# A change to a kernel

A Trainium2 kernel in raw Bass. Each change is traced through the code before it is run; then its result is given, and at the end why.

## The inputs

From the reference program:

~~~python
D_MODEL = 1024
BATCH = 1
SEQ = 256
DEPTH = 2
GRID_W = 64
CTX_LEN = 256
N_MOD = 9
D_FF = 2816
RMS_EPS = 1e-6
NEG_INF = -1e30
ROPE_THETA = 10000.0
N_MIX_GROUPS = 4
GROUP_W = D_MODEL // N_MIX_GROUPS
MIX_W = N_MIX_GROUPS * GROUP_W
MLA_HEADS = 4
MLA_NOPE = 64
MLA_ROPE = 32
MLA_V = GROUP_W // MLA_HEADS
MLA_Q_LORA = 256
MLA_KV_LORA = 128
MLA_QBLK = 128
NAT_HEADS = 4
NAT_HD = GROUP_W // NAT_HEADS
NAT_KR = 8
NAT_KC = 16
GDN_HEADS = 4
GDN_DK = 64
GDN_DV = GROUP_W // GDN_HEADS
GDN_CHUNK = 64
SSM_HEADS = 4
SSM_P = GROUP_W // SSM_HEADS
SSM_GROUPS = 2
SSM_STATE = 128
SSM_CHUNK = 128
CONV_K = 5
MLA_COLS = MLA_Q_LORA + MLA_KV_LORA + MLA_ROPE
NAT_COLS = 3 * GROUP_W
GDN_QK = GDN_HEADS * GDN_DK
GDN_QKV = 2 * GDN_QK + GDN_HEADS * GDN_DV
GDN_COLS = GDN_QKV + GROUP_W + 4 * GDN_HEADS
SSM_XBC = GROUP_W + 2 * SSM_GROUPS * SSM_STATE
SSM_COLS = GROUP_W + SSM_XBC + 2 * SSM_HEADS
IN_COLS = MLA_COLS + NAT_COLS + GDN_COLS + SSM_COLS
~~~

The reference program's inputs, by name, type and shape:

~~~text
x: float32 [1, 256, 1024]
c: float32 [1, 1024]
ctx: float32 [1, 256, 1024]
c_ctx: float32 [1024]
w_mod: float32 [2, 1024, 9216]
b_mod: float32 [2, 9216]
norm_g: float32 [2, 6, 1024]
ffn1_w1: float32 [2, 1024, 2816]
ffn1_w3: float32 [2, 1024, 2816]
ffn1_w2: float32 [2, 2816, 1024]
ffn2_w1: float32 [2, 1024, 2816]
ffn2_w3: float32 [2, 1024, 2816]
ffn2_w2: float32 [2, 2816, 1024]
w_in: float32 [2, 1024, 3256]
w_out: float32 [2, 1024, 1024]
mla_gq: float32 [2, 256]
mla_gkv: float32 [2, 128]
mla_wuq: float32 [2, 256, 384]
mla_wukv: float32 [2, 128, 512]
mla_gout: float32 [2, 256]
nat_rpb: float32 [2, 4, 15, 31]
nat_gout: float32 [2, 256]
gdn_conv_w: float32 [2, 5, 768]
gdn_a_log: float32 [2, 2, 4]
gdn_dt_bias: float32 [2, 2, 4]
gdn_gnorm: float32 [2, 64]
ssm_conv_w: float32 [2, 5, 768]
ssm_conv_b: float32 [2, 768]
ssm_a_log: float32 [2, 2, 4]
ssm_dt_bias: float32 [2, 2, 4]
ssm_d: float32 [2, 4]
ssm_gnorm: float32 [2, 256]
~~~

## The kernel

This version passes the check below. Parts that the changes do not touch are left out, as marked.

~~~python
from contextlib import ExitStack
import numpy as np
import concourse.bass as bass
from concourse import mybir
F32 = mybir.dt.float32
F32R = mybir.dt.float32r
ALU = mybir.AluOpType
ACT = mybir.ActivationFunctionType
AX = mybir.AxisListType.X
P = 128
RING = 4
SLOT = 8 * 272
# ... lines 13 to 15 left out
C_IDENT, C_ONES, C_TRI, C_NEG, C_HALF, C_NATM = 0, 128, 256, 512, 768, 896
# ... lines 17 to 30 left out
    first = np.clip(q - window // 2, 0, grid_w - window)
# ... lines 32 to 54 left out
def trunk(nc, out, consts, x, c, ctx, c_ctx, w_mod, b_mod, norm_g, ffn1_w1, ffn1_w3, ffn1_w2,
# ... lines 56 to 58 left out
    LAYERS, D, _ = w_in.shape
    KC = D // P
    FF = ffn1_w1.shape[2]
    FB = FF // P
    LAT, CTX = x.shape[1], ctx.shape[1]
    T = LAT + CTX
    HALF = CTX
    assert LAT == CTX == 256 and D == 1024 and FF == 2816
    NMOD = w_mod.shape[2] // D
# ... lines 68 to 72 left out
    HB = FB // PARTS
    MOD_PIECES = NMOD * D // 256
    IN_PIECES = [(1184, 256), (1440, 256), (1696, 256), (1952, 272), (2224, 256), (2480, 256), (2736, 256),
# ... lines 76 to 93 stand in the diff
        def sb(name, shape):
            return es.enter_context(nc.sbuf_tensor(name, shape, F32))
        arena_at = -(-nc.sbuf_base // 32) * 32
        arena = sb("arena", [P, ARENA])
        cst = sb("cst", [P, C_END])
        xT = sb("xT", [P, KC, T])
        uT = sb("uT", [P, KC, T])
# ... lines 101 to 110 stand in the diff
        gates = sb("gates", [P, 12, NT, 16])
        small = sb("small", [P, 64])
        mlaw = sb("mlaw", [P, 2 * 384 + 512])
        ps = [es.enter_context(nc.psum_tensor(f"bank{b}", [P, 512], F32)) for b in range(8)]
        sems = {}
        def sem(name):
            if name not in sems:
                sems[name] = es.enter_context(nc.semaphore(name))
            return sems[name]
        ident = cst[:, C_IDENT:C_IDENT + P]
# ... lines 121 to 126 left out
        def view(at, *shape, parts=slice(0, P)):
            n = int(np.prod(shape))
            v = arena[parts, at:at + n]
            if len(shape) == 1:
                return v
            names = "abcd"[:len(shape)]
            return v.rearrange(f"p ({' '.join(names)}) -> p {' '.join(names)}",
                               **{k: s for k, s in zip(names, shape)})
# ... lines 135 to 140 left out
        silu_t = view(27648, 2, T)
# ... lines 142 to 148 stand in the diff
        dtr = view(8256, NT, 8)
# ... lines 150 to 196 left out
        def rows(w):
            return w.rearrange("(k p) n -> p k n", p=P)
        weights_landed = [sem(f"weights_landed{s}") for s in range(RING)]
        met = sem("met")
        def landed(eng, n0, j, turns=0):
            eng.wait_ge(weights_landed[(n0 + j) % RING], 32 * ((n0 + j) // RING + 1) + 32 * turns)
        def over_pieces(eng, count, body, peel=0, last=1):
            turns = (count - last) // RING
            for p in range(peel * RING):
                body(p // RING, p % RING, p)
            with eng.Fori(peel, turns) as turn:
                for j in range(RING):
                    body(turn, j, None)
            for p in range(turns * RING, count):
                body(turns, p - turns * RING, p)
        def meeting(eng):
            count = [0]
            def meet():
                count[0] += 1
                eng.drain().then_inc(met, 1)
                eng.wait_ge(met, 4 * count[0])
            return meet
        def linked(eng, s):
            count = [0]
            def link(ins):
                count[0] += 1
                ins.then_inc(s, 1)
                eng.wait_ge(s, count[0])
            return link
        pieces_done = sem("pieces_done")
# ... lines 227 to 233 stand in the diff
        x_ready, x_squared, x_scaled = sem("x_ready"), sem("x_squared"), sem("x_scaled")
        u_dve, u_act = sem("u_dve"), sem("u_act")
# ... lines 236 to 259 left out
        def att_units(l):
            tiles = range(NT) if l < LAYERS - 1 else (2, 3)
            return [(mx, t, h) for mx in range(2) for t in tiles for h in range(NH)]
# ... lines 263 to 266 left out
        def y_before(l, j):
# ... lines 268 to 276 stand in the diff
            def piece(n, turn, srcs):
                if n >= RING:
                    before = SPLITS_BEFORE[n - RING]
                    if before is None:
                        sp.wait_ge(pieces_done, n - RING + 1 + RING * turn)
                    else:
                        sp.wait_ge(wl_ready, before + 1 + RING * turn)
                for dst, src in srcs:
                    sp.dma_start(dst, src).then_inc(weights_landed[n % RING], 16)
            def cols(n, k, w):
                return ring[:, n % RING, 0:k * w].rearrange("p (k w) -> p k w", k=k)
            def stage(n0, count, srcs):
                for j in range(RING):
                    piece(n0 + j, 0, srcs(j, n0 + j))
                whole = count // RING
                if whole > 1:
                    with sp.Fori(0, whole - 1) as turn:
                        for j in range(RING, 2 * RING):
# ... lines 295 to 305 stand in the diff
                    return [(dst[:, i], w[:, :, bass.ds(p * P + part * HB * P, P)])
                            for i, w in enumerate((w1, w3))]
                return srcs
            def down_srcs(w2, part):
                def srcs(p, n):
                    dst = cols(n, HB, P)
                    return [(dst[:, a:b, :], w2[:, part * HB + a:part * HB + b, bass.ds(p * P, P)])
                            for a, b in ((0, 6), (6, HB))]
                return srcs
            def ffn(l, f, w1, w3, w2):
                for part in range(PARTS):
                    stage(FIRST_PIECE[f"up{part}", l, f], HB, up_srcs(rows(w1[l]), rows(w3[l]), part))
                    stage(FIRST_PIECE[f"down{part}", l, f], KC, down_srcs(rows(w2[l]), part))
            sp.dma_start(cst[:, :], consts[:, :]).then_inc(params_in, 16)
            for t in range(NT):
                src = (ctx if t < 2 else x)[0, (t % 2) * P:(t % 2 + 1) * P, :]
                sp.dma_start(xin[:, t, :], src).then_inc(params_in, 16)
# ... lines 323 to 325 left out
            for l in range(LAYERS):
# ... lines 327 to 339 left out
                for at, gp, sp_ in ((0, gdn_dt_bias, ssm_dt_bias), (16, gdn_a_log, ssm_a_log)):
                    for kind, par in enumerate((gp, sp_)):
                        dst = gpar[:, l, at:at + 16].rearrange("p (d k h) -> p d k h", d=2, k=2)[:, :, kind, :]
                        rows_of.append((dst, par[l].partition_broadcast(P)))
                rows_of.append((gpar[:, l, 32:36], ssm_d[l].partition_broadcast(P)))
                for dst, src in rows_of:
# ... lines 346 to 354 stand in the diff
                    dst = cols(n, KC, w)
                    piece(n, 0, [(dst[:, h:h + 4, :], wi[:, h:h + 4, c0:c0 + w]) for h in (0, 4)])
# ... lines 357 to 361 left out
                    with nc.allow_non_contiguous_dma(reason="Toeplitz expansion of the window bias"):
                        for t in range(2):
                            for rq in range(2):
                                for h in range(NH):
                                    at = ((l * NH + h) * 15 + 7 - (2 * t + rq)) * 31 + 15 - (RW - 1)
# ... lines 367 to 377 stand in the diff
        @block.tensor
        def _(pe):
            meet = meeting(pe)
            def landed(n, turn=0):
                pe.wait_ge(weights_landed[n % RING], 32 * (n // RING + 1) + 32 * turn)
            def setup():
# ... lines 384 to 389 left out
                pe.transpose(ps[1][:, 0:16], crow[0:16, :], ident[0:16, 0:16]).then_inc(setup_t, 1)
                for m in range(KC):
                    if m >= 6:
                        pe.wait_ge(setup_copied, m - 5)
                    for t in range(NT):
# ... lines 395 to 422 stand in the diff
                for m in range(blocks):
# ... lines 424 to 437 stand in the diff
                pe.matmul(bank, w_hi, x_lo, start=False, stop=False)
                return pe.matmul(bank, w_lo, x_hi, start=False, stop=last)
            def ffn(l, f, hs):
                t0 = HALF * hs[0]
                i = 2 * l + f
                y0 = y_before(l, 2 * f)
                for part in range(PARTS):
                    u, d = FIRST_PIECE[f"up{part}", l, f], FIRST_PIECE[f"down{part}", l, f]
                    g0 = FB * i + HB * part
                    def up(turn, j, p):
                        b = (u + j) % 2
                        pe.wait_ge(wl_ready, SPLITS_BEFORE[u] + j + 1 + turn * RING)
                        pe.wait_ge(gated, g0 + j - 1 + GATE_CREDIT + turn * RING)
# ... lines 451 to 459 left out
                    def down(turn, j, p):
                        b = (d + j) % 2
                        pe.wait_ge(wl_ready, SPLITS_BEFORE[d] + j + 1 + turn * RING)
                        pe.wait_ge(y_copied, y0 + KC * part + j - 1 + Y_CREDIT + turn * RING)
                        for k in range(HB):
                            if j == 0:
                                pe.wait_ge(hl_ready, g0 + k + 1 + GATE_CREDIT)
# ... lines 467 to 469 left out
                        last.then_inc(pieces_done, 1)
                    over_pieces(pe, KC, down)
            def proj(l):
                n0 = FIRST_PIECE["in", l]
                pe.wait_ge(u_dve, 8 * (3 * l + 2))
                pe.wait_ge(u_act, 8 * (3 * l + 2))
                piece = None
                for n, (kind, j, c0, w, _) in enumerate(UNITS):
# ... lines 478 to 494 left out
                    last.then_inc(proj_ready, 1)
# ... lines 496 to 505 stand in the diff
                for h in range(NH):
                    for k in range(2):
# ... lines 508 to 513 stand in the diff
                wv = mlaw[:, 768:1280].rearrange("p (h n) -> p h n", h=NH)[:, :, 64:128]
# ... lines 515 to 527 left out
            def attention(l):
# ... lines 529 to 560 left out
                def weigh(u):
# ... lines 562 to 566 left out
                    for b in range(keys(t)):
# ... lines 568 to 573 stand in the diff
                    if 1 <= u <= len(units):
# ... lines 575 to 580 stand in the diff
                        last = pe.transpose(ps[b][:, t * P:(t + 1) * P],
# ... lines 582 to 591 stand in the diff
                    for d in range(2):
                        pe.matmul(ps[7][:, t * 16 + d * 8:t * 16 + d * 8 + 8], tri(d),
                                  g[:, t, d * 8:d * 8 + 8], start=True, stop=True)
# ... lines 595 to 600 stand in the diff
                    if n >= 2:
# ... lines 602 to 720 left out
            def out_proj(l, hs):
                t0 = HALF * hs[0]
                for j in range(OUT_PIECES):
                    n = FIRST_PIECE["out", l] + j
                    landed(n)
                    w = ring[:, n % RING, 0:2048].rearrange("p (k n) -> p k n", k=KC)
                    for b in range(2):
                        m = 2 * j + b
                        pe.wait_ge(y_copied, y_before(l, 1) + m - 1 + Y_CREDIT)
                        for k in range(KC):
                            last = pe.matmul(ps[Y_BANKS[m % 2]][:, t0:T], w[:, k, b * P:(b + 1) * P],
                                             uT[:, k, t0:T], start=k == 0, stop=k == KC - 1)
                        last.then_inc(y_mixed, 1)
                    pe.drain().then_inc(pieces_done, 1)
            def store():
                pe.wait_ge(x_ready, 8 * 3 * LAYERS)
                for t in range(2):
                    for i in range(2):
                        for m in range(4):
                            last = pe.transpose(ps[2 * t + i][:, m * P:(m + 1) * P],
                                                xT[:, 4 * i + m, CTX + t * P:CTX + (t + 1) * P], ident)
# ... lines 742 to 754 stand in the diff
                attention(l)
# ... lines 756 to 759 left out
                meet()
# ... lines 761 to 771 stand in the diff
            meet = meeting(act)
            link = linked(act, sem("act_link"))
            A = nc.scalar.activation
            def setup():
# ... lines 776 to 783 left out
                for m in range(KC):
                    act.wait_ge(setup_t, 3 + m)
# ... lines 786 to 799 stand in the diff
                A(wh[:, n % 2, 0:floats], ring[:, n % RING, 0:floats], ACT.Copy).then_inc(wh_ready, 1)
# ... lines 801 to 807 stand in the diff
                    if p:
# ... lines 809 to 827 stand in the diff
                for part in range(PARTS):
                    u, d = FIRST_PIECE[f"up{part}", l, f], FIRST_PIECE[f"down{part}", l, f]
                    g0 = FB * i + HB * part
                    def up(turn, j, p):
# ... lines 832 to 835 left out
                        act.wait_ge(w1_done, g0 + j + 1 + turn * RING)
                        act.wait_ge(hl_ready, g0 + j - 1 + GATE_CREDIT + turn * RING)
                        A(silu_t[:, j % 2, t0:T], ps[2 * (j % 2)][:, t0:T], ACT.Silu).then_inc(silu_done, 1)
                        act.wait_ge(gated, g0 + j + 1 + GATE_CREDIT + turn * RING)
                        A(hh[:, bass.ds(turn * RING + j, 1), t0:T], silu_t[:, j % 2, t0:T].unsqueeze(1),
                          ACT.Copy).then_inc(hh_ready, 1)
# ... lines 842 to 848 left out
            def proj(l):
                for n, (kind, j, c0, w, (to, b)) in enumerate(UNITS):
# ... lines 851 to 860 left out
                    else:
                        dst = {"zgG": zgG, "zgS": zgS, "dtr": dtr, "natv": natv}[to][:, b, :]
                        src = bank[:, 0:w]
                    A(dst, src, ACT.Copy, scale=scale).then_inc(proj_copied, 1)
                for b in range(12):
                    act.wait_ge(conv_done, 12 * l + b + 1)
                    bias = prm[:, l, 180 + b - 6:181 + b - 6] if b >= 6 else 0.0
                    A(convT[:, b, :], convT[:, b, :], ACT.Silu, bias=bias)
# ... lines 869 to 880 stand in the diff
                act.wait_ge(sem("mla_v"), l + 1)
                for t in range(NT):
                    A(mlav[:, t, :], ps[t // 2][:, (t % 2) * 256:(t % 2) * 256 + 256], ACT.Copy
                      ).then_inc(sem("mla_v_copied"), 1)
# ... lines 885 to 890 stand in the diff
                    if u >= 2:
                        act.wait_ge(sem("att_turned"), u0 + u - 1)
                    if u >= 4:
# ... lines 894 to 899 stand in the diff
                t0 = HALF * halves(l, True)[0]
                for b in range(4):
# ... lines 902 to 908 stand in the diff
                    A(qksq[:, b, :], ps[b][:, :], ACT.Sqrt, bias=epsc[:, 1:2] if b < 2 else epsc[:, 0:1],
                      scale=grow).then_inc(sem("qk_std"), 1)
                act.wait_ge(sem("gate_abs"), l + 1)
                A(gates[:, 2], gates[:, 1], ACT.Exp, scale=-1.0)
# ... lines 913 to 920 stand in the diff
                    A(dst[:, :, (n % 2) * P:(n % 2 + 1) * P],
                      ps[4 + n % 2][:, :].rearrange("p (t n) -> p t n", t=NT), ACT.Copy
                      ).then_inc(sem("tm_copied"), 1)
            def exps(bank, dst, t, d, kind, s):
                for h in range(NH):
                    c0 = d * 8 + kind * 4 + h
                    last = A(dst[:, d, h * P:(h + 1) * P], bank[:, h * P:(h + 1) * P], ACT.Exp,
                             bias=gates[:, 1, t, c0:c0 + 1])
                last.then_inc(s, 1)
            def invert(l):
                for t in range(NT):
# ... lines 932 to 937 left out
                    for s in range(1, N_LEVELS):
                        c0 = w0 * N_LEVELS + 2 * s
                        for d in range(2):
                            act.wait_ge(sem("p1_ready"), c0 + d + 1)
                            A(P1[:, d, :], ps[2 + d][:, :], ACT.Copy).then_inc(sem("p1_copied"), 1)
# ... lines 943 to 959 left out
            def store():
                for i in range(4):
                    act.wait_ge(sem("out_turned"), i + 1)
# ... lines 963 to 976 stand in the diff
# ... lines 977 to 981 left out
# ... lines 982 to 992 stand in the diff
            meet = meeting(dve)
            link = linked(dve, sem("dve_link"))
            V = nc.vector
            TT, STT, TS = V.tensor_tensor, V.scalar_tensor_tensor, V.tensor_scalar
            def wide(a, n):
                return a.unsqueeze(len(a.shape)).to_broadcast([*a.shape, n])
# ... lines 999 to 1008 left out
            def split_rest(n, s, floats):
                dve.wait_ge(wh_ready, s + 1)
                at = ring[:, n % RING, 0:floats]
                TT(wl[:, n % 2, 0:floats], at, wh[:, n % 2, 0:floats].bitcast(F32), ALU.subtract
                   ).then_inc(wl_ready, 1)
# ... lines 1014 to 1038 stand in the diff
                        TT(uT[:, m, t0:T], xT[:, m, t0:T], rms[:, t0:T], ALU.mult).then_inc(x_scaled, 1)
                    if 1 <= m <= KC:
# ... lines 1041 to 1047 stand in the diff
                        TT(ul[:, b, t0:T], uT[:, b, t0:T], uh[:, b, t0:T].bitcast(F32), ALU.subtract
                           ).then_inc(ul_ready, 1)
            def y_block(q, m, y1, at, more=0):
# ... lines 1051 to 1054 left out
                TT(yacc[:, at[1]:T], yacc[:, at[1]:T], ysq[:, at[1]:T], ALU.add).then_inc(y_summed, 1)
# ... lines 1056 to 1061 stand in the diff
                        TT(y(m), y(m), rms[:, t0:T], ALU.mult).then_inc(y_scaled, 1)
                    if m:
                        dve.wait_ge(y_scaled, 8 * q + m)
                        for h in hs:
                            o = slice(h * HALF, (h + 1) * HALF)
                            a = h * HALF - t0
                            last = STT(xT[:, m - 1, o], y(m - 1)[:, a:a + HALF], gpost[:, j, m - 1, h:h + 1],
                                       xT[:, m - 1, o], ALU.mult, ALU.add)
                        last.then_inc(x_ready, 1)
            def ffn(l, f, hs):
# ... lines 1072 to 1074 left out
                for part in range(PARTS):
                    u, d = FIRST_PIECE[f"up{part}", l, f], FIRST_PIECE[f"down{part}", l, f]
                    g0 = FB * i + HB * part
                    def up(turn, j, p):
# ... lines 1079 to 1082 left out
                        dve.wait_ge(pieces_done, u + j + 1 + turn * RING)
                        dve.wait_ge(silu_done, g0 + j + 1 + turn * RING)
                        ht = silu_t[:, j % 2, t0:T]
                        TT(ht, ht, ps[2 * (j % 2) + 1][:, t0:T], ALU.mult).then_inc(gated, 1)
                        dve.wait_ge(hh_ready, g0 + j + 1 + turn * RING)
# ... lines 1088 to 1371 left out
            def out_proj(l, hs):
                t0 = HALF * hs[0]
                q = 3 * l + 1
                V.memset(yacc[:, :], 0.0).then_inc(y_summed, 1)
                for m in range(KC):
                    dve.wait_ge(y_mixed, 8 * l + m + 1)
                    y = view(m * T + t0, T - t0)
                    V.tensor_copy(y, ps[Y_BANKS[m % 2]][:, t0:T]).then_inc(y_copied, 1)
                    y_block(q, m, y_before(l, 1) + m + 1, (y, t0))
                postnorm(l, 1, hs, lambda m: view(m * T + t0, T - t0))
            setup()
# ... lines 1383 to 1394 stand in the diff
                attention(l)
# ... lines 1396 to 1398 left out
                invert(l)
# ... lines 1400 to 1409 stand in the diff
            G = nc.gpsimd
            def wide(a, n):
                return a.unsqueeze(len(a.shape)).to_broadcast([*a.shape, n])
# ... lines 1413 to 1415 left out
            for l in range(LAYERS):
                pool.wait_ge(u_dve, 8 * (3 * l + 2))
# ... lines 1418 to 1482 left out
~~~

## The check

Each version is built for the chip and then run in the instruction-level simulator with its race detector on. The run must end, and the outputs must be finite and agree with the reference within bounds. A version can fail by a data race, a semaphore race, a deadlock, NaN or inf, wrong values, a read of memory that it has not written, or a refusal by the build. The simulator fills memory that was never written with NaN and refuses most reads of bytes that still belong to an earlier tile.

## Change 1, to the kernel above

~~~diff
--- before.py
+++ after.py
@@ -76,18 +76,29 @@
                  (2992, 264), (0, 256), (256, 160), (416, 256), (672, 256), (928, 256)]
     OUT_PIECES = D // 256
     FFN_PIECES = [(f"{way}{part}", count) for part in range(PARTS) for way, count in (("up", HB), ("down", KC))]
-    stages = []
+    MOD_PLAN = {("start", 0): 16, ("gap0", 0): 4, ("mix", 0): 24, ("gap1", 0): 4, ("gap2", 0): 4,
+                ("gap0", 1): 4, ("mix", 1): 12, ("gap1", 1): 4}
+    assert sum(MOD_PLAN.values()) == LAYERS * MOD_PIECES
+    stages = [(("start", 0), MOD_PLAN["start", 0], False)]
     for l in range(LAYERS):
-        stages += [(("mod", l), MOD_PIECES, False)]
-        stages += [((f"{name}", l, 0), count, True) for name, count in FFN_PIECES]
-        stages += [(("in", l), len(IN_PIECES), False), (("out", l), OUT_PIECES, False)]
-        stages += [((f"{name}", l, 1), count, True) for name, count in FFN_PIECES]
+        stages += [((name, l, 0), count, True) for name, count in FFN_PIECES]
+        stages += [(("gap0", l), MOD_PLAN["gap0", l], False), (("in", l), len(IN_PIECES), False),
+                   (("mix", l), MOD_PLAN["mix", l], False), (("out", l), OUT_PIECES, False),
+                   (("gap1", l), MOD_PLAN["gap1", l], False)]
+        stages += [((name, l, 1), count, True) for name, count in FFN_PIECES]
+        if ("gap2", l) in MOD_PLAN:
+            stages += [(("gap2", l), MOD_PLAN["gap2", l], False)]
     FIRST_PIECE, SPLITS_BEFORE, n_split = {}, [], 0
     for name, count, is_split in stages:
         FIRST_PIECE[name] = len(SPLITS_BEFORE)
         for _ in range(count):
             SPLITS_BEFORE.append(n_split if is_split else None)
             n_split += is_split
+    MOD_FIRST, MOD_PIECE = {}, []
+    for place, count in MOD_PLAN.items():
+        MOD_FIRST[place] = len(MOD_PIECE)
+        MOD_PIECE += range(FIRST_PIECE[place], FIRST_PIECE[place] + count)
+    MOD_STEPS = KC + 1
     es = ExitStack()
     with es:
         ARENA = 29184
@@ -101,10 +112,11 @@
         ring = sb("ring", [P, RING, SLOT])
         prm = sb("prm", [P, LAYERS, 196])
         gpar = sb("gpar", [P, LAYERS, 36])
-        modT = sb("modT", [P, NMOD * KC, 2])
+        modT = sb("modT", [P, LAYERS, NMOD * KC, 2])
         gpre = sb("gpre", [P, 3, KC, 2])
         gpost = sb("gpost", [P, 3, KC, 2])
         scT = sb("scT", [P, KC, 2])
+        mod_row = sb("mod_row", [2, 256])
         epsc = sb("epsc", [P, 2])
         std = sb("std", [P, 64])
         rst = sb("rst", [P, 64])
@@ -142,7 +154,6 @@
         ysq = silu_t[:, 0, :]
         rms = silu_t[:, 1, :]
         yacc = view(28672, T)
-        mod_rows = [view(27648 + 256 * b, 256, parts=slice(0, 2)) for b in range(2)]
         convT = view(0, 12, T)
         zgG = view(6144, NT, 272)
         zgS = view(7232, NT, 256)
@@ -227,7 +238,7 @@
         wh_ready, wl_ready = sem("wh_ready"), sem("wl_ready")
         uh_ready, ul_ready = sem("uh_ready"), sem("ul_ready")
         hh_ready, hl_ready = sem("hh_ready"), sem("hl_ready")
-        row_copied, row_turned = sem("row_copied"), sem("row_turned")
+        row_copied, row_turned, mod_copied = sem("row_copied"), sem("row_turned"), sem("mod_copied")
         params_in, mla_w_in, nat_bias_in = sem("params_in"), sem("mla_w_in"), sem("nat_bias_in")
         setup_t, setup_copied = sem("setup_t"), sem("setup_copied")
         mod_ready = sem("mod_ready")
@@ -268,9 +279,27 @@
             return (2 * PARTS + 1) * KC * l + (0, PARTS * KC, (PARTS + 1) * KC)[j]
         def halves(l, after):
             return (0, 1) if l < LAYERS - 1 or not after else (1,)
+        def pre_halves(l, j):
+            return halves(l, j == 2)
+        def post_halves(l, j):
+            return halves(l, j >= 1)
+        def after(l, j):
+            return (l, j + 1) if j < 2 else (l + 1, 0)
         def tiles_of(hs):
             return [2 * h + i for h in hs for i in range(2)]
-        SUBS = ((0, False), (1, True), (2, True))
+        def gap_pieces(l, j):
+            if (f"gap{j}", l) not in MOD_PLAN:
+                return [None] * 4
+            g0 = MOD_FIRST[f"gap{j}", l]
+            return [((g0 + i) * MOD_STEPS, (g0 + i + 1) * MOD_STEPS) for i in range(4)]
+        def mix_steps(l):
+            a, b = MOD_FIRST["mix", l], MOD_FIRST["mix", l] + MOD_PLAN["mix", l]
+            prep = [((a + i) * MOD_STEPS, (a + j) * MOD_STEPS) for i, j in ((0, 1), (1, 3))]
+            scans = [((b - i) * MOD_STEPS, (b - j) * MOD_STEPS) for i, j in ((6, 5), (5, 2), (2, 0))]
+            first, last, turns = prep[1][1], scans[0][0], len(att_units(l)) + 2
+            each = -(-(last - first) // turns)
+            att = [(min(first + each * u, last), min(first + each * (u + 1), last)) for u in range(turns)]
+            return prep, att, scans
         block = es.enter_context(nc.Block())
         @block.sync
         def _(sp):
@@ -295,11 +324,14 @@
                             piece(n0 + j, turn, srcs(turn * RING + j, n0 + j))
                 for j in range(whole * RING, count):
                     piece(n0 + j, 0, srcs(j, n0 + j))
-            def mod_srcs(wm):
-                def srcs(p, n):
-                    dst = cols(n, KC, 256)
-                    return [(dst[:, h:h + 4, :], wm[:, h:h + 4, bass.ds(p * 256, 256)]) for h in (0, 4)]
-                return srcs
+            def mod_pieces(place):
+                if place not in MOD_PLAN:
+                    return
+                for g in range(MOD_FIRST[place], MOD_FIRST[place] + MOD_PLAN[place]):
+                    l, p = divmod(g, MOD_PIECES)
+                    n = MOD_PIECE[g]
+                    src = rows(w_mod[l])[:, :, p * 256:(p + 1) * 256]
+                    piece(n, 0, [(cols(n, KC, 256)[:, h:h + 4, :], src[:, h:h + 4, :]) for h in (0, 4)])
             def up_srcs(w1, w3, part):
                 def srcs(p, n):
                     dst = ring[:, n % RING, 0:2048].rearrange("p (w k n) -> p w k n", w=2, k=KC)
@@ -346,9 +378,10 @@
                     sp.dma_start(dst, src).then_inc(params_in, 16)
                 dmas += len(rows_of)
             assert dmas == PARAM_DMAS
+            mod_pieces(("start", 0))
             for l in range(LAYERS):
-                stage(FIRST_PIECE["mod", l], MOD_PIECES, mod_srcs(rows(w_mod[l])))
                 ffn(l, 0, ffn1_w1, ffn1_w3, ffn1_w2)
+                mod_pieces(("gap0", l))
                 wi, wo = rows(w_in[l]), rows(w_out[l])
                 for j, (c0, w) in enumerate(IN_PIECES):
                     n = FIRST_PIECE["in", l] + j
@@ -367,11 +400,14 @@
                                     src = bass.AP(nat_rpb.tensor, at, [(1, RW), (31, ROWS), (1, RW)])
                                     dst = natb[rq * RW:(rq + 1) * RW, t, h, :].rearrange("p (r k) -> p r k", r=ROWS)
                                     sp.dma_start(dst, src).then_inc(nat_bias_in, 16)
+                mod_pieces(("mix", l))
                 for j in range(OUT_PIECES):
                     n = FIRST_PIECE["out", l] + j
                     dst = cols(n, KC, 256)
                     piece(n, 0, [(dst[:, h:h + 4, :], wo[:, h:h + 4, j * 256:(j + 1) * 256]) for h in (0, 4)])
+                mod_pieces(("gap1", l))
                 ffn(l, 1, ffn2_w1, ffn2_w3, ffn2_w2)
+                mod_pieces(("gap2", l))
             sp.wait_ge(sem("out_copied"), 4)
             sp.dma_start(out.rearrange("b (t p) n -> p (b t) n", p=P), view(0, 2, D)).then_inc(sem("stored"), 16)
             sp.wait_ge(sem("stored"), 16)
@@ -395,28 +431,26 @@
                         last = pe.transpose(ps[(2 + m) % 8][:, t * P:(t + 1) * P],
                                             xin[:, t, m * P:(m + 1) * P], ident)
                     last.then_inc(setup_t, 1)
-            def mod(l):
-                n0, m0 = FIRST_PIECE["mod", l], MOD_PIECES * l
-                def turn_row(turn, j, before):
-                    pe.wait_ge(row_copied, m0 + j + 1 + RING * turn)
-                    for b in range(2):
-                        last = pe.matmul(ps[7][:, bass.ds((turn * RING + j) * 4 + 2 * b, 2)],
-                                         mod_rows[before][:, b * P:(b + 1) * P], ident[0:2, 0:2],
-                                         start=True, stop=True)
-                    last.then_inc(row_turned, 1)
-                def body(turn, j, p):
-                    landed(n0 + j, turn)
-                    if l or p is None or p >= 2:
-                        pe.wait_ge(row_copied, m0 + j - 1 + RING * turn)
-                    w = ring[:, (n0 + j) % RING, 0:2048].rearrange("p (k n) -> p k n", k=KC)
-                    for k in range(KC):
-                        last = pe.matmul(ps[j % 2][0:2, 0:256], scT[:, k, :], w[:, k, :],
-                                         start=k == 0, stop=k == KC - 1)
-                    last.then_inc(pieces_done, 1)
-                    if p != 0:
-                        turn_row(turn, j - 1, (j - 1) % 2)
-                over_pieces(pe, MOD_PIECES, body, peel=1, last=0)
-                turn_row(0, MOD_PIECES - 1, 1)
+            def mod_work(first, last):
+                for step in range(first, last):
+                    g, k = divmod(step, MOD_STEPS)
+                    n = MOD_PIECE[g]
+                    if k == 0:
+                        landed(n)
+                        if g:
+                            pe.wait_ge(mod_copied, g)
+                    if k < KC:
+                        last_one = pe.matmul(ps[6][0:2, 0:256], scT[:, k, :],
+                                             ring[:, n % RING, k * 256:(k + 1) * 256],
+                                             start=k == 0, stop=k == KC - 1, skip_group_check=True)
+                        if k == KC - 1:
+                            last_one.then_inc(pieces_done, 1)
+                    else:
+                        pe.wait_ge(row_copied, g + 1)
+                        for b in range(2):
+                            turned = pe.matmul(ps[6][:, 256 + 2 * b:258 + 2 * b], mod_row[:, b * P:(b + 1) * P],
+                                               ident[0:2, 0:2], start=True, stop=True, skip_group_check=True)
+                        turned.then_inc(row_turned, 1)
             def norm(n, src, blocks, ready, t0):
                 if n:
                     pe.wait_ge(rms_ready, n)
@@ -424,14 +458,26 @@
                     ready(m)
                     last = pe.matmul(ps[5][:, t0:T], ones, src(m), start=m == 0, stop=m == blocks - 1)
                 last.then_inc(sums_ready, 1)
-            def prenorm(l, j, hs):
-                t0 = HALF * hs[0]
+            def prenorm(l, j):
+                t0 = HALF * pre_halves(l, j)[0]
                 norm(6 * l + 2 * j, lambda m: sq[:, m, t0:T], KC,
                      lambda m: pe.wait_ge(x_squared, 8 * (3 * l + j) + m + 1), t0)
-            def postnorm(l, j, hs):
-                t0 = HALF * hs[0]
+            def postnorm(l, j):
+                t0 = HALF * post_halves(l, j)[0]
                 norm(6 * l + 2 * j + 1, lambda m: yacc[:, t0:T], 1,
                      lambda m: pe.wait_ge(y_summed, 9 * (3 * l + j + 1)), t0)
+            def gap(l, j):
+                m = gap_pieces(l, j)
+                if m[0]:
+                    mod_work(*m[0])
+                postnorm(l, j)
+                if m[0]:
+                    mod_work(*m[1])
+                    mod_work(*m[2])
+                if after(l, j)[0] < LAYERS:
+                    prenorm(*after(l, j))
+                if m[0]:
+                    mod_work(*m[3])
             def split_product(bank, w_parts, x_parts, first, last):
                 (w_hi, w_lo), (x_hi, x_lo) = w_parts, x_parts
                 pe.matmul(bank, w_hi, x_hi, start=first, stop=False)
@@ -496,10 +542,13 @@
                     if n + 1 == NU or UNITS[n + 1][1] != j:
                         pe.drain().then_inc(pieces_done, 1)
             def mla_prep(l):
+                prep = mix_steps(l)[0]
+                mod_work(*prep[0])
                 pe.wait_ge(sem("c_squared"), 3 * (l + 1))
                 for m in range(2):
                     pe.matmul(ps[5][:, :], ones, csq[:, m, :], start=m == 0, stop=m == 1)
                 pe.matmul(ps[7][:, :], ones, csq[:, 2, :], start=True, stop=True).then_inc(sem("c_sums"), 1)
+                mod_work(*prep[1])
                 pe.wait_ge(sem("c_normed"), l + 1)
                 pe.wait_ge(mla_w_in, 32 * (l + 1))
                 wq = mlaw[:, 0:768].rearrange("p (k n) -> p k n", k=2)
@@ -508,6 +557,7 @@
                         last = pe.matmul(ps[h][0:96, :], wq[:, k, h * 96:(h + 1) * 96], cT[:, k, :],
                                          start=k == 0, stop=k == 1)
                     last.then_inc(sem("mla_q"), 1)
+                pe.wait_ge(mod_copied, prep[1][1] // MOD_STEPS)
                 for h in range(NH):
                     pe.matmul(ps[4 + h][0:64, :], mlaw[:, 768 + h * P:768 + h * P + 64], cT[:, 2, :],
                               start=True, stop=True).then_inc(sem("mla_k"), 1)
@@ -568,6 +618,7 @@
                         last = pe.matmul(ps[4 + u % 2][:, 0:64], probT[:, u % 2, b * P:(b + 1) * P],
                                          v[:, b, h * 64:(h + 1) * 64], start=b == 0, stop=b == keys(t) - 1)
                     last.then_inc(sem("att_weighed"), 1)
+                shares = mix_steps(l)[1]
                 for u in range(len(units) + 2):
                     if u < len(units):
                         scores(u)
@@ -575,6 +626,7 @@
                         turn(u - 1)
                     if u >= 2:
                         weigh(u - 2)
+                    mod_work(*shares[u])
                 pe.wait_ge(sem("att_normed"), l + 1)
                 for b in range(4):
                     for t in tiles_of(halves(l, True)):
@@ -582,10 +634,13 @@
                                             att_o[:, b // 2, t, (b % 2) * P:(b % 2 + 1) * P], ident)
                     last.then_inc(sem("att_feature_major"), 1)
             def scan_prep(l):
+                shares = mix_steps(l)[2]
+                mod_work(*shares[0])
                 pe.wait_ge(sem("qk_squared"), l + 1)
                 for b in range(4):
                     pe.matmul(ps[b][:, :], cst[:, C_PAIR:C_PAIR + P], qksq[:, b, :], start=True, stop=True
                               ).then_inc(sem("qk_sums"), 1)
+                mod_work(*shares[1])
                 pe.wait_ge(sem("g_ready"), l + 1)
                 g = gates[:, 5]
                 for t in range(NT):
@@ -595,6 +650,7 @@
                 for t in range(NT):
                     last = pe.matmul(ps[7][:, 64 + t * 16:80 + t * 16], ones, g[:, t, :], start=True, stop=True)
                 last.then_inc(sem("g_cumulated"), 1)
+                mod_work(*shares[2])
                 for n, b in enumerate((4, 5, 6, 7, 8, 9, 2, 3)):
                     if n == 6:
                         pe.wait_ge(sem("qk_normed"), 4 * (l + 1))
@@ -742,13 +798,11 @@
                         last.then_inc(sem("out_turned"), 1)
             setup()
             meet()
+            mod_work(0, MOD_PLAN["start", 0] * MOD_STEPS)
+            prenorm(0, 0)
             for l in range(LAYERS):
-                both, hs = halves(l, False), halves(l, True)
-                mod(l)
-                prenorm(l, 0, both)
-                ffn(l, 0, both)
-                postnorm(l, 0, both)
-                prenorm(l, 1, both)
+                ffn(l, 0, pre_halves(l, 0))
+                gap(l, 0)
                 proj(l)
                 meet()
                 mla_prep(l)
@@ -761,11 +815,10 @@
                 scan(l)
                 scan_out(l)
                 meet()
-                out_proj(l, hs)
-                postnorm(l, 1, hs)
-                prenorm(l, 2, hs)
-                ffn(l, 1, hs)
-                postnorm(l, 2, hs)
+                out_proj(l, post_halves(l, 1))
+                gap(l, 1)
+                ffn(l, 1, pre_halves(l, 2))
+                gap(l, 2)
             store()
         @block.scalar
         def _(act):
@@ -786,14 +839,18 @@
                     A(xT[:, m, :], ps[(2 + m) % 8][:, :], ACT.Copy).then_inc(setup_copied, 1)
                 for l in range(LAYERS):
                     link(A(gpar[:, l, 16:32], gpar[:, l, 16:32], ACT.Exp))
-            def mod(l):
-                n0, m0 = FIRST_PIECE["mod", l], MOD_PIECES * l
-                def body(turn, j, p):
-                    act.wait_ge(pieces_done, n0 + j + 1 + turn * RING)
-                    if l or p is None or p >= 2:
-                        act.wait_ge(row_turned, m0 + j - 1 + turn * RING)
-                    A(mod_rows[j % 2], ps[j % 2][0:2, 0:256], ACT.Copy).then_inc(row_copied, 1)
-                over_pieces(act, MOD_PIECES, body, peel=1, last=0)
+            def mod_work(first, last):
+                for step in range(first, last):
+                    g, k = divmod(step, MOD_STEPS)
+                    l, p = divmod(g, MOD_PIECES)
+                    if k == KC - 1:
+                        act.wait_ge(pieces_done, MOD_PIECE[g] + 1)
+                        A(mod_row[:, :], ps[6][0:2, 0:256], ACT.Copy).then_inc(row_copied, 1)
+                    elif k == KC:
+                        act.wait_ge(row_turned, g + 1)
+                        A(modT[:, l, 2 * p:2 * p + 2, :],
+                          ps[6][:, 256:260].rearrange("p (b v) -> p b v", b=2), ACT.Copy
+                          ).then_inc(mod_copied, 1)
             def round_piece(n, turn, floats):
                 act.wait_ge(weights_landed[n % RING], 32 * (n // RING + 1) + 32 * turn)
                 act.wait_ge(pieces_done, n - 1 + RING * turn)
@@ -801,7 +858,8 @@
             def norm(n, t0):
                 act.wait_ge(sums_ready, n + 1)
                 A(rms[:, t0:T], ps[5][:, t0:T], ACT.Sqrt, bias=epsc[:, 0:1], scale=1.0 / D).then_inc(rms_ready, 1)
-            def prenorm(l, j, hs):
+            def prenorm(l, j, piece=None):
+                hs = pre_halves(l, j)
                 t0 = HALF * hs[0]
                 p = 3 * l + j
                 for m in range(KC):
@@ -809,19 +867,32 @@
                         act.wait_ge(x_ready, 8 * (p - 1) + m + 1)
                     A(sq[:, m, t0:T], xT[:, m, t0:T], ACT.Square).then_inc(x_squared, 1)
                 norm(6 * l + 2 * j, t0)
-                act.wait_ge(mod_ready, l + 1)
+                if piece:
+                    mod_work(*piece)
+                act.wait_ge(mod_ready, p + 1)
                 for m in range(KC):
                     if 0 in hs:
                         act.wait_ge(x_scaled, 8 * p + m + 1)
                         A(uT[:, m, 0:CTX], uT[:, m, 0:CTX], ACT.Identity, scale=gpre[:, j, m, 0:1],
-                          bias=modT[:, 3 * j * KC + m, 0:1]).then_inc(u_act, 1)
+                          bias=modT[:, l, 3 * j * KC + m, 0:1]).then_inc(u_act, 1)
                     if j != 1:
                         act.wait_ge(u_dve, 8 * p + m + 1)
                         if 0 in hs:
                             act.wait_ge(u_act, 8 * p + m + 1)
                         A(uh[:, m, t0:T], uT[:, m, t0:T], ACT.Copy).then_inc(uh_ready, 1)
-            def postnorm(l, j, hs):
-                norm(6 * l + 2 * j + 1, HALF * hs[0])
+            def gap(l, j):
+                m = gap_pieces(l, j)
+                if m[0]:
+                    mod_work(*m[0])
+                norm(6 * l + 2 * j + 1, HALF * post_halves(l, j)[0])
+                if m[0]:
+                    mod_work(*m[1])
+                    mod_work(*m[2])
+                l2, j2 = after(l, j)
+                if l2 < LAYERS:
+                    if j2 != 1:
+                        round_piece(FIRST_PIECE["up0", l2, j2 // 2], 0, 2048)
+                    prenorm(l2, j2, m[3])
             def ffn(l, f, hs):
                 t0 = HALF * hs[0]
                 i = 2 * l + f
@@ -869,12 +940,15 @@
                 A(zgG[:, :, 0:256], zgG[:, :, 0:256], ACT.Silu)
                 A(zgS[:, :, :], zgS[:, :, :], ACT.Silu)
             def mla_prep(l):
+                prep = mix_steps(l)[0]
                 for b in range(3):
                     A(csq[:, b, :], cT[:, b, :], ACT.Square).then_inc(sem("c_squared"), 1)
+                mod_work(*prep[0])
                 act.wait_ge(sem("c_sums"), l + 1)
                 A(csq[:, 0, :], ps[5][:, :], ACT.Sqrt, bias=epsc[:, 0:1], scale=1.0 / 256)
                 A(csq[:, 1, :], ps[7][:, :], ACT.Sqrt, bias=epsc[:, 0:1], scale=1.0 / 128
                   ).then_inc(sem("c_std"), 1)
+                mod_work(*prep[1])
                 for h in range(NH):
                     act.wait_ge(sem("mla_q"), NH * l + h + 1)
                     A(mqT[0:96, h, :], ps[h][0:96, :], ACT.Copy, scale=MLA_SCALE).then_inc(sem("mla_q_copied"), 1)
@@ -885,6 +959,7 @@
             def attention(l):
                 units = att_units(l)
                 u0 = ATT_BEFORE[l]
+                shares = mix_steps(l)[1]
                 for u, (mx, t, h) in enumerate(units):
                     n = (4 if t >= 2 else 2) * P
                     act.wait_ge(sem("att_max"), u0 + u + 1)
@@ -894,6 +969,9 @@
                         act.wait_ge(sem("att_out"), u0 + u - 3)
                     A(prob[:, u % 2, 0:n], ps[u % 2][:, 0:n], ACT.Exp, bias=small[:, u % 4:u % 4 + 1],
                       accum_out=small[:, 8 + u % 4:9 + u % 4]).then_inc(sem("att_exp"), 1)
+                    mod_work(*shares[u])
+                for share in shares[len(units):]:
+                    mod_work(*share)
                 act.wait_ge(sem("att_sums"), l + 1)
                 A(std[:, 0:8], small[:, 24:32], ACT.Sqrt, bias=epsc[:, 0:1], scale=1.0 / 256
                   ).then_inc(sem("att_std"), 1)
@@ -902,7 +980,9 @@
                     act.wait_ge(sem("att_feature_major"), 4 * l + b + 1)
                     A(uT[:, b, t0:T], ps[b][:, t0:T], ACT.Copy, scale=prm[:, l, 189 + b:190 + b])
             def scan_prep(l):
+                shares = mix_steps(l)[2]
                 A(qksq[:, :, :], convT[:, 0:4, :], ACT.Square).then_inc(sem("qk_squared"), 1)
+                mod_work(*shares[0])
                 for b in range(4):
                     act.wait_ge(sem("qk_sums"), 4 * l + b + 1)
                     grow = GDN_SCALE ** -2 if b < 2 else 1.0
@@ -913,8 +993,10 @@
                 A(gates[:, 7, :, 0:8], zgG[:, :, 256:264], ACT.Exp, scale=-1.0).then_inc(sem("gate_exp"), 1)
                 act.wait_ge(sem("gate_w"), l + 1)
                 A(gates[:, 4], gates[:, 3], ACT.Ln).then_inc(sem("gate_ln"), 1)
+                mod_work(*shares[1])
                 act.wait_ge(sem("gates_cumulated"), l + 1)
                 A(gates[:, 2:5], gates[:, 8:11], ACT.Exp).then_inc(sem("decays_ready"), 1)
+                mod_work(*shares[2])
                 for n in range(8):
                     act.wait_ge(sem("tm_turned"), 8 * l + n + 1)
                     dst = (v_tm, v_tm, x_tm, x_tm, b_tm, b_tm, k_tm, k_tm)[n]
@@ -963,14 +1045,12 @@
                     A(view(i * 512, 512), ps[i][:, :], ACT.Copy).then_inc(sem("out_copied"), 1)
             setup()
             meet()
+            mod_work(0, MOD_PLAN["start", 0] * MOD_STEPS)
+            round_piece(FIRST_PIECE["up0", 0, 0], 0, 2048)
+            prenorm(0, 0)
             for l in range(LAYERS):
-                both, hs = halves(l, False), halves(l, True)
-                mod(l)
-                round_piece(FIRST_PIECE["up0", l, 0], 0, 2048)
-                prenorm(l, 0, both)
-                ffn(l, 0, both)
-                postnorm(l, 0, both)
-                prenorm(l, 1, both)
+                ffn(l, 0, pre_halves(l, 0))
+                gap(l, 0)
                 proj(l)
                 meet()
                 mla_prep(l)
@@ -982,11 +1062,9 @@
                 meet()
                 scan(l)
                 meet()
-                postnorm(l, 1, hs)
-                round_piece(FIRST_PIECE["up0", l, 1], 0, 2048)
-                prenorm(l, 2, hs)
-                ffn(l, 1, hs)
-                postnorm(l, 2, hs)
+                gap(l, 1)
+                ffn(l, 1, pre_halves(l, 2))
+                gap(l, 2)
             store()
         @block.vector
         def _(dve):
@@ -1014,25 +1092,29 @@
             def neg_a():
                 for l in range(LAYERS):
                     link(TS(gpar[:, l, 16:32], gpar[:, l, 16:32], -1.0, None, ALU.mult))
-            def mod(l):
-                dve.wait_ge(row_turned, MOD_PIECES * (l + 1))
-                pm = ps[7][:, 0:2 * NMOD * KC].rearrange("p (m v) -> p m v", v=2)
-                link(TT(modT[:, :, :], pm, wide(prm[:, l, 0:72], 2), ALU.add))
-                for j in range(3):
-                    def part(i):
-                        return modT[:, (3 * j + i) * KC:(3 * j + i + 1) * KC, :]
-                    g = [wide(prm[:, l, 72 + (2 * j + i) * KC:72 + (2 * j + i + 1) * KC], 2) for i in range(2)]
-                    STT(gpre[:, j], part(1), 1.0, g[0], ALU.add, ALU.mult)
-                    last = STT(gpost[:, j], part(2), 1.0 if j == 1 else 0.5, g[1], ALU.mult, ALU.mult)
-                link(last)
+            def part(l, i):
+                return modT[:, l, i * KC:(i + 1) * KC, :]
+            def pre_gains(l, j):
+                dve.wait_ge(mod_copied, MOD_PIECES * l + 12 * j + 8)
+                both = modT[:, l, 3 * j * KC:(3 * j + 2) * KC, :]
+                link(TT(both, both, wide(prm[:, l, 3 * j * KC:(3 * j + 2) * KC], 2), ALU.add))
+                g = wide(prm[:, l, 72 + 2 * j * KC:72 + (2 * j + 1) * KC], 2)
+                link(STT(gpre[:, j], part(l, 3 * j + 1), 1.0, g, ALU.add, ALU.mult))
                 V.memset(small[:, 58:59], 0.0).then_inc(mod_ready, 1)
+            def post_gains(l, j):
+                dve.wait_ge(mod_copied, MOD_PIECES * l + 12 * j + 12)
+                gate = part(l, 3 * j + 2)
+                link(TT(gate, gate, wide(prm[:, l, (3 * j + 2) * KC:(3 * j + 3) * KC], 2), ALU.add))
+                g = wide(prm[:, l, 72 + (2 * j + 1) * KC:72 + (2 * j + 2) * KC], 2)
+                link(STT(gpost[:, j], gate, 1.0 if j == 1 else 0.5, g, ALU.mult, ALU.mult))
             def norm(n, t0):
                 dve.wait_ge(rms_ready, n + 1)
                 link(V.reciprocal(rms[:, t0:T], rms[:, t0:T]))
-            def prenorm(l, j, hs):
-                t0 = HALF * hs[0]
+            def prenorm(l, j):
+                t0 = HALF * pre_halves(l, j)[0]
                 p = 3 * l + j
                 norm(6 * l + 2 * j, t0)
+                pre_gains(l, j)
                 i = 2 * l + j // 2
                 for m in range(KC + 2):
                     if m < KC:
@@ -1041,7 +1123,7 @@
                         dve.wait_ge(x_scaled, 8 * p + m)
                         b = m - 1
                         TS(uT[:, b, CTX:T], uT[:, b, CTX:T], gpre[:, j, b, 1:2],
-                           modT[:, 3 * j * KC + b, 1:2], ALU.mult, ALU.add).then_inc(u_dve, 1)
+                           modT[:, l, 3 * j * KC + b, 1:2], ALU.mult, ALU.add).then_inc(u_dve, 1)
                     if m >= 2 and j != 1:
                         b = m - 2
                         dve.wait_ge(uh_ready, KC * i + b + 1)
@@ -1056,6 +1138,7 @@
             def postnorm(l, j, hs, y):
                 t0 = HALF * hs[0]
                 q = 3 * l + j
+                post_gains(l, j)
                 norm(6 * l + 2 * j + 1, t0)
                 for m in range(KC + 1):
                     if m < KC:
@@ -1383,12 +1466,10 @@
             meet()
             neg_a()
             for l in range(LAYERS):
-                both, hs = halves(l, False), halves(l, True)
-                mod(l)
                 split_rest(FIRST_PIECE["up0", l, 0], SPLITS_BEFORE[FIRST_PIECE["up0", l, 0]], 2048)
-                prenorm(l, 0, both)
-                ffn(l, 0, both)
-                prenorm(l, 1, both)
+                prenorm(l, 0)
+                ffn(l, 0, pre_halves(l, 0))
+                prenorm(l, 1)
                 conv(l)
                 meet()
                 mla_prep(l)
@@ -1400,10 +1481,10 @@
                 meet()
                 scan(l)
                 meet()
-                out_proj(l, hs)
+                out_proj(l, post_halves(l, 1))
                 split_rest(FIRST_PIECE["up0", l, 1], SPLITS_BEFORE[FIRST_PIECE["up0", l, 1]], 2048)
-                prenorm(l, 2, hs)
-                ffn(l, 1, hs)
+                prenorm(l, 2)
+                ffn(l, 1, pre_halves(l, 2))
         @block.gpsimd
         def _(pool):
             meet = meeting(pool)
~~~

### Trace

1. Hunks in order.
- Stages: a modulation plan replaces the per-layer "mod" stage. MOD_FIRST, MOD_PIECE and MOD_STEPS = 9 are new.
- Buffers: modT gains a layer axis, mod_row [2,256] is new, and the arena mod_rows go.
- Semaphores: mod_copied is new. mod_ready now counts per prenorm.
- Helpers: pre_halves, post_halves, after, gap_pieces, mix_steps.
- SP: mod_pieces are placed at start, gap0, mix, gap1 and gap2.
- PE: mod_work uses ps[6] columns 0:256 and 256:260. gap() interleaves it with the norms. Shares go into mla_prep, attention and scan_prep, with one extra mod_copied wait before mla_k.
- ACT: the mirrored mod_work. round_piece moves into gap.
- DVE: pre_gains and post_gains replace mod.

2. Plan numbers. MOD_PIECES = 9*1024/256 = 36. The plan sums to 16+4+24+4+4+4+12+4 = 72 = 2*36, so the assert holds. Cumulative counts: start 16, gap0 20, mix 44, gap1 48, gap2 52, then gap0 56, mix 68, gap1 72.
`gap2` of layer 1 is absent. SP returns early, gap_pieces gives None, and after(1,2) = (2,0) skips the prenorm on PE and ACT.

3. Do the gains see all their pieces? pre_gains waits for 36l+12j+8: 8, 20, 32, 44, 56, 68. The pieces issued by those points are 16, 20, 48, 52, 56, 72. post_gains waits for 12, 24, 36, 48, 60, 72, against 16, 44, 48, 52, 68, 72. All can be reached. A piece fills chunks 2p and 2p+1. Chunks up to (3j+2)*8 need 12j+8 pieces and up to (3j+3)*8 need 12j+12, so both thresholds cover the bytes.

4. The tightest is prenorm(0,1), which wants 20. PE in gap(0,0) runs piece 16, postnorm, 17, 18, prenorm sums, 19. ACT runs 16, norm, 17, 18, squares, norm, then `mod_work(*piece)` for 19, then `act.wait_ge(mod_ready, p + 1)`. DVE waits on mod_copied 20 after its reciprocal. Piece 19 needs nothing from DVE after that, so there is no cycle. mod_ready rises once per pre_gains, the (p+1)th for prenorm p, behind a link that waits for gpre.

5. mod_work handshake, g=0: eight matmuls into ps[6][0:2,0:256], the last raising pieces_done. ACT waits for MOD_PIECE[0]+1 = 1 and copies into mod_row. PE waits for row_copied 1, then writes columns 256:258 and 258:260. ACT waits for row_turned 1 and copies to modT, raising mod_copied 1. For g=1 PE waits for mod_copied 1. No two engines are in bank 6 at once from this work, and mod_row is not rewritten before it is turned. The start flag on the transposes clears the bank's written bits, as the Trainium skill's PSUM page states. The row sum was already finished and copied, and the next piece starts with its own flag, so no open sum is lost. A share may stop mid-sum in attention, so does any other matmul there use bank 6? Scores use ps[u%2] and weigh uses ps[4+u%2]. The feature turn uses 0 to 3. The bank index of the probability turn is not settled by the printed lines.

6. Piece order. pieces_done assumes the ring order. The stages go ffn, gap0, in, mix, out, gap1, ffn, gap2, and PE consumes them so. Positions: up0 at 16, gap0 at 54, in at 58 (13 pieces), mix at 71, out at 95, gap1 at 99, up0 at 103, gap2 at 141, layer 1 at 145. All pieces carry two DMAs, 32 per turn of a slot. SP piece 103 waits for pieces_done 100. ACT's round_piece(103) waits for pieces_done 102, that is 99 to 101 done. ACT does m[0] to m[2] before it, and PE reaches them without a wait on that rounding. Piece 102 is not required, so leaving m[3] for later is sound. For layer 1, n=145 wants 144, pieces up to 143, the same shape.

7. Is wh or wl overwritten too early at the moved round_piece? wh[n%2] was last read for the final down pieces, which pieces_done n-1 covers. DVE's split follows wh_ready, so PE's old reads of wl are also behind it.

8. mla_prep. PE runs piece a, the sums, two pieces, mla_q, then `pe.wait_ge(mod_copied, prep[1][1] // MOD_STEPS)`. Layer 0: a=20, prep[1] = (189, 207), 207//9 = 23. So bank 6 has been read before the k product for h=2 writes it. ACT runs the squares, piece a, the Sqrts, the two pieces, and then the q copies. Of ACT's steps, PE's pieces wait only for those that come before mla_q, so they pair up. Attention later writes ps[6] after the mla_k copies. The lines between are left out, though mla_prep's v copies stand there.

9. Attention shares. Layer 0: 32 units, 34 turns, first 207, last 38*9 = 342, each = 4. 34*4 = 136 covers 135. Layer 1: a=56, first 531, last 558, 18 turns, each 2, 36 covers 27. At turn u PE runs scores(u), turn(u-1), weigh(u-2), share u. ACT runs exp(u), then share u. ACT's exp(u) needs att_max u+1, which rests on scores(u), and att_turned u-1, which rests on turn(u-2). All precede PE's share u. ACT drains the last two shares after the loop. No cycle shows on printed lines.

10. scan_prep. Layer 0 shares are pieces 38, 39 to 41, 42 to 43. PE does the middle share before g_ready. ACT does it after gate_ln, which needs qk_sums (already issued) and gate_w from DVE. DVE's gate_w cannot rest on g_ready, which follows it in the gate chain. The last share is after g_cumulated on PE and after decays_ready on ACT, and the token-major turns follow on both. ps[7], 0 to 3 and 4 to 5 are disjoint from 6.

11. gap0 to proj: might proj write bank 6 while ACT still reads piece 19's columns? proj waits for u_dve 8*(3l+2). DVE produces those after pre_gains waited for mod_copied 20 (56 in layer 1), the final gap piece. That read is closed.

12. Gap entry: `mod_work(*m[0])` writes ps[6] straight after ffn or out_proj, with only the landed wait for its weights and mod_copied g before it. The last y blocks are still being copied by DVE out of `ps[Y_BANKS[m % 2]]`. If Y_BANKS held 6, PE would overwrite it unordered, because y_summed is awaited only afterwards. Y_BANKS is in left-out lines. Printed uses take 0 to 3 for up and 5 for the norms, so 4 and 7 remain possible. Nothing printed shows 6.

13. modT and gains across layers: ACT writes modT[:, 1] while layer 0's is read, at separate bytes. Layer 1's rewrite of gpre lies past meets after ACT's layer 0 reads. After the first, a prenorm rewrites rms only after x_ready through x_squared. Growth in SBUF is 576+1024 bytes, and C_END is not printed.

14. SP order: mix pieces are queued behind the window-bias DMAs, while mla_prep already needs the first. The lines just before them are left out, and a wait there on something inside mla_prep would hang. None is visible.

15. Weighing: the counts, thresholds and handshakes agree on every trip traced. The riskiest new access is the bank 6 write at the gap's start, ordered against earlier mod work by `pe.wait_ge(mod_copied, g)` and free of y only if Y_BANKS excludes 6. Next is bank 6 against mla_k, closed by the added wait. The forecast is a pass, with a bank race as the main alternative.

Verdict before the run: it passes the check (chance of passing: 72 in 100).

### Result

The version passed the check.

## Why change 1 passed

A near version deadlocked:

~~~text
DeadlockException: Deadlock detected!
simulate(): machine quiescent with 22 timeline(s) still parked — deadlock:
  Core 0: PE waits for ACT, ACT waits for DVE, DVE waits for PE.
  The program has branches, so an instruction said to be still to come may never run.
  Core 0: PE is stuck at I-3184 (Matmult, kernel.py:443): mod_copied (Sem114) is 23 and must be >= 24. ACT I-12161 (Activation, kernel.py:851) would add 1, but comes 2 instructions after I-12158, where ACT is stuck; 48 more instructions would add to it.
[cut]
~~~

From that version to this one:

~~~diff
--- before.py
+++ after.py
@@ -970,7 +970,6 @@
                     A(prob[:, u % 2, 0:n], ps[u % 2][:, 0:n], ACT.Exp, bias=small[:, u % 4:u % 4 + 1],
                       accum_out=small[:, 8 + u % 4:9 + u % 4]).then_inc(sem("att_exp"), 1)
-                    if u:
-                        mod_work(*shares[u - 1])
-                for share in shares[len(units) - 1:]:
+                    mod_work(*shares[u])
+                for share in shares[len(units):]:
                     mod_work(*share)
                 act.wait_ge(sem("att_sums"), l + 1)
~~~

The easiest place to break is attention. PE runs `mod_work(*shares[u])` after `scores(u)`, and ACT must serve the same steps without first needing scores that PE issues later. ACT's `mod_work(*shares[u])` directly after exp(u) ensures this: exp(u) rests on scores(u), turn(u-2) and, from u = 4, earlier outputs, all before PE's share u.

The near version ran share u-1 after exp(u). In layer 0 the shares start at step 207, four steps each, so share 2 is 215 to 218. Step 215 turns piece 23 (its `row_copied` came from step 214, in share 1). Step 216 opens piece 24 and waits for `mod_copied` 24. ACT raises that at step 215, in share 2, which the near version reaches only after exp(3). Exp(3) needs `att_max`, hence scores(3), which PE issues after share 2.

The message agrees: PE stuck with `mod_copied` 23 where 24 is needed, ACT waiting for DVE, DVE for PE. That I-12158 is exp(3) or its wait is likely; the message does not name it.

The deciding rule comes from the code: an engine runs its stream in order, so a handshake inside a share must be answered before the peer's next dependency on later work. Elsewhere, `pe.wait_ge(mod_copied, prep[1][1] // MOD_STEPS)` (23 in layer 0) keeps bank 6 safe before the k products.

The trace in hindsight. The forecast was right. Step 9 decided it: it set PE's share u against exp(u) and found everything ACT needs issued earlier. It left out the `att_out` wait, which rests on units older still. Steps 5, 8, 10, 12 and 14 leaned on left-out lines: the probability turn's bank, the lines between the k products and attention, what `gate_w` rests on, `Y_BANKS`, and the lines just before the window-bias DMAs. The pass settles these for the simulator: no hang in 10 or 14, no bank race in 5, 8 or 12, and the build found space for step 13's growth. It settles nothing about a chip, which was not run.

To carry over. When small pieces of a ping-pong between two engines are woven into a pipelined loop, check that the answering engine reaches share u using only work the asking engine issued before its own share u. Find the first share that crosses a piece boundary and run its waits by number.
